# A change to a kernel

A Trainium2 kernel in raw Bass. Each change is traced through the code before it is run; then its result is given, and at the end why.

## The inputs

From the reference program:

~~~python
D_MODEL = 1024
BATCH = 1
SEQ = 512
DEPTH = 1
MIX_WIDTH = D_MODEL
POOL_WIDTH = D_MODEL // 4
POOL_WINDOWS = (2, 4, 8, 16)
POOL_GROUP = POOL_WIDTH // len(POOL_WINDOWS)
HEAD_DIM = 64
ATTN_WIDTH = MIX_WIDTH - POOL_WIDTH
N_HEADS = ATTN_WIDTH // HEAD_DIM
DILATED_CONFIGS = ((128, 1), (512, 4), (2048, 16))
BLOCK = 128
ROPE_THETA = 10000.0
IN_WIDTH = POOL_WIDTH + 3 * ATTN_WIDTH
_FF_RAW = -(-8 * D_MODEL // 3)
D_FF = ((_FF_RAW + 255) // 256) * 256
EPS = 1e-6
CHUNK = 64
Q_BLOCK = 128
H_DIFF = 4
H_FOX = 6
H_CHUNK = 6
N_PREV_CHUNKS = 8
REL_CLIP = 128
D_FF_2 = 2816
CONV_WIDTH = 3
PLE_DIM = 256
NEG_INF = -1e30
W_DIFF = H_DIFF * HEAD_DIM
W_FOX = H_FOX * HEAD_DIM
W_CHUNK = H_CHUNK * HEAD_DIM
MIX_WIDTH_2 = W_DIFF + W_FOX + W_CHUNK
IN_SIZES = (W_DIFF,) * 5 + (W_FOX,) * 3 + (H_FOX,) + (W_CHUNK,) * 3
IN_COLS = sum(IN_SIZES)
IN_SPLITS = tuple(int(c) for c in np.cumsum(IN_SIZES)[:-1])
_drawn_inputs = setup_inputs
def setup_inputs(seed=0):
    out = dict(first_inputs(seed))
    for name, value in second_inputs(seed + 1).items():
        if name != "x":
            out[name + "_2"] = value
    return out
def setup_inputs(seed=0):
    import zlib
    import numpy as np
    out = dict(_drawn_inputs(seed))
    spreads = {}
    factors = {'qk_gain_2': 3.888,
     'lam_params_2': 8.0,
     'subln_gain_2': 5.3,
     'rel_bias_2': 8.0,
     'conv_b_2': 6.306,
     'ln_ple_2': 38.568,
     'ln_ffn_2': 3.699}
    for name, (base, spread) in spreads.items():
        noise = np.random.default_rng([zlib.crc32(name.encode()), seed]).standard_normal(out[name].shape)
        drawn = base * np.exp(spread * noise) if base else spread * noise
        out[name] = __import__('jax').numpy.asarray(drawn.astype(out[name].dtype))
    for name, factor in factors.items():
        out[name] = (out[name] * factor).astype(out[name].dtype)
    return out
~~~

## The kernel

This version passes the check below. Parts that the changes do not touch are left out, as marked.

~~~python
from contextlib import ExitStack
import numpy as np
import concourse.bass as bass
from concourse import mybir
P = 128
S = 512
T = S // P
D = 1024
KB = D // P
FF = 2816
MT = FF // P
HD = 64
EPS = 1e-6
ROOT = 1.0 / 32
CW = 256
RB = 2
# ... lines 17 to 34 left out
PAIRS = 6
NPROB = 4
FALLING = (3, 2, 1, 0)
POOL_PARTS = 4
OUT_ORDER = ((1, 2, 0, 3), (1, 2, 3, 0))
# ... lines 40 to 90 left out
class Slots:
# ... lines 92 to 101 left out
    def add(self, n, *steps):
        self.at.setdefault(n, []).extend(steps)
    def in_order(self):
        return [s for n in sorted(self.at) for s in sorted(self.at[n], key=self.rank)]
def mixer_plan(chunks, units, diff_maps, tables, outs, late):
    slots, first = Slots({k for k, chunk in enumerate(chunks) if chunk[0] == "d"}), {}
    n = loads = 0
    def low_parts(load, n, shared):
        for i, later in enumerate((0, 0) if shared else (0, 1, 2, 2)):
            slots.add(n + later, ("split_lo", load, i))
        if shared:
            slots.add(n + 1, ("split_rest", load, 1))
    for k, chunk in enumerate(chunks):
        first[k] = n
        if k == 0 and diff_maps:
            for i, tile in enumerate(FIRST_TILES):
                slots.add(n + i, ("proj", 0) + tile)
            n, loads = n + 2 * T, 2
            for i in range(2):
                slots.add(n - 2, ("split", 2, i))
            for i in range(2):
                slots.add(n - 2, ("split_lo", 2, i))
            slots.add(n - 2, ("split_rest", 2, 1))
            continue
        for half in range(1 if chunk[0] == "pool" else 2):
            loads += 1
            for i in range(2):
                slots.add(n + i, ("split", loads, i))
            low_parts(loads, n, diff_maps and loads >= 12)
# ... lines 131 to 140 left out
    for k, chunk in enumerate(chunks):
# ... lines 142 to 151 left out
        for t in range(T):
# ... lines 153 to 157 left out
            slots.add(n + {"d": 2, "fox": 1, "chk": 1}.get(kind, 0), ("rows", k, t))
# ... lines 159 to 162 left out
        if kind in ATTENDED:
            queries = n + {"d": 3, "fox": 2, "chk": 2}.get(kind, 1)
            keys = queries + (kind == "d")
            slots.add(queries, ("turn", k, 0))
            slots.add(keys, ("turn", k, 1))
            ready[maps_of(chunk)[0] // 2] = keys + (4 if chunk == ("fox", 0) else 2)
    at = -1
    for n, (m, t) in enumerate(units):
        at = max(at + 1, ready[m // 2])
        slots.add(at, ("S", m, t))
        for step in tables.get(n, ()):
# ... lines 174 to 189 left out
    for j in range(2):
        for k in range(RB):
            slots.add(first[8 + j] + 4 + 2 * k if diff_maps else end - 4 + 2 * j + k, ("out_rows", j, k))
        slots.add(end, ("split", loads + 1, j))
        if diff_maps:
            slots.add(end, ("split_lo", loads + 1, j))
        else:
            slots.add(end + 1 + j, ("split_rest", loads + 1, j))
    if diff_maps:
        slots.add(end, ("split_rest", loads + 1, 1))
    for i, n in enumerate(outs):
        slots.add(end + n, ("out", i // 2, i % 2))
    steps = slots.in_order()
    for step, mark in late:
        steps.insert(steps.index(mark) if mark in steps else len(steps), step)
    return steps
def block1_plan():
    chunks = [("qkv", p) for p in range(PAIRS)]
# ... lines 208 to 222 left out
class Counts:
    def __init__(self, steps, base):
        self.of, self.n = {}, dict(base)
        for s in steps:
# ... lines 227 to 230 left out
            if kind == "rows" or kind == "poolproj" and s[3] == POOL_PARTS - 1:
                self.n["bank"] += 1
            if kind in ("turn", "PV", "PVd", "mixT", "decay", "poolmix"):
                self.n["shared"] += 1
            if kind in ("turn", "S", "sum", "E", "N", "N2", "mix", "PV", "out_rows"):
# ... lines 236 to 238 left out
            if kind == "turn" and s[2] == 0:
                self.n["queries"] += 1
def two_blocks_kernel(nc, A, out):
    chunks1, units1, steps1 = block1_plan()
    chunks2, units2, steps2 = block2_plan()
    counted = dict.fromkeys(("product", "bank", "shared", "turned", "turn", "queries", "S", "sum", "E", "N", "N2", "mix", "PV",
                             "combine", "out_rows"), 0)
    n1 = Counts(steps1, counted)
    N_OUT, N_DOWN, N_UP = D // (RB * P), MT // RB, 2 * (MT // 2)
    N_ROWS = N_OUT - 2
    C_OUT1 = 2 * PAIRS + 1
    C_UP1 = C_OUT1 + N_OUT
    C_DOWN1 = C_UP1 + 4
    C_MIX2 = C_DOWN1 + N_DOWN
    C_OUT2 = C_MIX2 + 2 * len(chunks2)
    C_UP2 = C_OUT2 + N_OUT
# ... lines 255 to 259 left out
    G_UP1 = G_OUT1 + T * N_OUT
# ... lines 261 to 264 left out
    G_UP2 = G_OUT2 + T * N_OUT
# ... lines 266 to 270 left out
    mixers = []
    for b, (cnt, steps, chunks, units, c0, norm) in enumerate(((n1, steps1, chunks1, units1, 0, 0),
                                                               (n2, steps2, chunks2, units2, C_MIX2, 2))):
        m = Mixer()
        m.b, m.cnt, m.steps, m.chunks, m.c0, m.norm = b, cnt, steps, chunks, c0, norm
        m.c_out = (C_OUT1, C_OUT2)[b]
        m.g_out = cnt.n["product"] - 2 * T
        m.unit = {s[1:]: cnt.of[s]["S"] for s in steps if s[0] == "S"}
        m.chunk_of_map = {map_: k for k, c in enumerate(chunks) if c[0] in ATTENDED for map_ in maps_of(c)}
        m.loads, m.load_at, m.consumed, m.bank_free, m.work_free, m.ring_at = [], {}, [], {}, {}, {}
        bank_free, work_free = {}, 0
        for k, chunk in enumerate(chunks):
            for half in range(1 if chunk[0] == "pool" else 2):
                m.load_at[k, half] = len(m.loads)
                m.loads.append((k, KH * half, KB if chunk[0] == "pool" else KH))
                last = ("poolproj", k, 1, POOL_PARTS - 1) if chunk[0] == "pool" else ("proj", k, half, T - 1)
                m.consumed.append(cnt.of[last]["product"] + 1)
            for t in range(2 if chunk[0] == "pool" else T):
                m.bank_free[k, t] = bank_free.get(t)
                bank_free[t] = cnt.of[("poolproj", k, t, POOL_PARTS - 1) if chunk[0] == "pool" else ("rows", k, t)]["bank"] + 1
            m.work_free[k] = work_free
            if chunk[0] in ATTENDED:
                work_free = cnt.of["turn", k, 1]["shared"] + 1
                m.ring_at[k] = len(m.ring_at)
        m.bank_end = bank_free
        m.values_hi = {}
        for s in steps:
# ... lines 298 to 300 left out
        for s in steps:
# ... lines 302 to 305 left out
        for key, u in m.unit.items():
            m.buffer_free[key] = turned.get(u - NPROB)
        m.mixed_free = {m.unit[2 * s[1], s[2]] + NPROB: cnt.of[s]["mix"] + 1 for s in steps if s[0] == "mix"}
# ... lines 309 to 316 left out
        takers = [s for s in steps if s[0] in ("S", "T", "T2", "turn", "PV", "PVd", "mixT", "decay", "poolmix")]
        m.bank, m.returned, given = {}, {}, []
        for s in steps:
            if s[0] in ("S", "T", "T2", "turn", "PV", "PVd", "mixT", "decay", "poolmix"):
# ... lines 321 to 326 left out
        m.bank_last = {m.bank[s]: given[n] for n, s in enumerate(takers)}
        m.first_rows = cnt.of["out", 0, T - 1]["product"] + 1 - m.g_out
        mixers.append(m)
    dmas = [1] * C_END
    for m in mixers:
        for n, (k, kb0, kbs) in enumerate(m.loads):
# ... lines 333 to 335 left out
    def more_dmas(b, slot):
        first = (C_UP1, C_UP2)[b]
        c = first + (slot - first) % 2
        return raw_count(c) - (8 * c + 16 - 8 * (c % 2))
    def turn_of(mx, k, key):
        base = 6 * (mx.ring_at[k] % 2) + key
# ... lines 342 to 347 stand in the diff
    def value_pair(mx, k):
        return {"qkv": 0, "fox": 0, "chk": 3}[mx.chunks[k][0]] + mx.chunks[k][1]
    def pair_map(mx, pair):
        return 8 * mx.b + 2 * pair
    def table_of_map(m):
        return 6 + m // 2 if m < 8 else None if m < 14 else m - 14
# ... lines 354 to 360 left out
    with ExitStack() as ctx:
        def sb(name, shape, dt=F32):
            return ctx.enter_context(nc.sbuf_tensor(name, shape, dt))
        def sem(name):
            return ctx.enter_context(nc.semaphore(name))
# ... lines 366 to 419 left out
        w_sum = [at(f"w_sum{i}", kib, [P, KH, P]) for i, kib in enumerate((56, 58, 104, 106))]
        p1, p35, p5 = (at(name, kib, [P, 2, HALF]) for name, kib in (("p1", 88), ("p35", 90), ("p5", 92)))
        t_sums = [at(f"t_sum{i}", 20 + 4 * i, [P, KH, HALF]) for i in range(4)]
        t_hi = [at(f"t_hi{i}", kib, [P, KH, HALF], F32R) for i, kib in enumerate((60, 68, 76))]
        t_lo = [at(f"t_lo{i}", kib, [P, KH, HALF], F32R) for i, kib in enumerate((64, 72, 84))]
        t3_lo = at("t3_lo", 88, [P, KH, HALF], F32R)
        t4_hi = at("t4_hi", 98.5, [P, KH, HALF], F32R)
        t4_lo = [at(f"t4_lo{i}", kib, [P, KH // 2, HALF], F32R) for i, kib in enumerate((96, 106))]
# ... lines 428 to 431 left out
        out_hi = [[at(f"out_hi{b}{j}", kib, [P, RB, S], F32R) for j, kib in enumerate(((24, 58), (24, 20))[b])] for b in range(2)]
        out_lo = [[at(f"out_lo{b}{j}", kib, [P, RB, S], F32R) for j, kib in enumerate(((66, 62), (28, 36))[b])] for b in range(2)]
        tmp = at("tmp", 48, [P, S])
        prob = at("prob", 50, [P, NPROB, S])
        ring = at("ring", 58, [P, 12, S], F32R)
# ... lines 437 to 480 left out
        dve_chain = sem("dve_chain")
        bank_read = sem("bank_read")
        sq_done = sem("sq_done")
        ss_done = sem("ss_done")
        rs_done = sem("rs_done")
        v_hi_done = sem("v_hi_done")
# ... lines 487 to 493 stand in the diff
        exp_done = sem("exp_done")
        rden_done = sem("rden_done")
        normed = sem("normed")
        ratio_done = sem("ratio_done")
        mixed = sem("mixed")
# ... lines 499 to 567 left out
        def gate_pieces(j, t):
            return [(i, at_, wide, G_GATE + T * j + t + (1 if at_ == 0 else 2))
                    for i, (c, t2, at_, wide) in enumerate(GATE_PIECES) if j == 2 * c + 1 and t == t2]
# ... lines 571 to 615 left out
        def by_tiles(rows):
            return rows.rearrange("p k (t n) -> p t k n", n=P)
# ... lines 618 to 623 left out
        def projection_weights(mx, n):
            k, kb0, kbs = mx.loads[n]
            slot, wide = (mx.c0 + n) % 2, width(mx.chunks[k])
            return [w[:, slot, 0:kbs * wide].rearrange("p (k n) -> p k n", n=wide) for w in (w_raw, w_hi, w_lo)]
        def load_piece(mx, n, piece, pieces):
            k, kb0, kbs = mx.loads[n] if n < len(mx.loads) else (None, 0, 0)
            size = (kbs * width(mx.chunks[k]) if n < len(mx.loads) else CHUNK) // pieces
# ... lines 631 to 636 left out
        def turn_scale(mx, g, rows):
            if mx.b == 0:
                return 1.0 if g else 0.125
            return gcol[rows, g:g + 1]
        def head_rows(j):
            return slice(HD * j, HD * j + HD), slice(HD * (1 - j), HD * (1 - j) + HD)
        def source_rows(src, j):
            at_ = 2 * OUT_ORDER[src[1]][j] if isinstance(src, tuple) else 2 * j
# ... lines 645 to 657 left out
        def _(sp):
            def load(c, slot, src, rows=False, first=False):
                if not first:
                    sp.wait_ge(lo_done, 4 * (c - 1))
                dst = (by_rows if rows else by_cols)(slot)[0]
                sp.dma_start(dst, src).then_inc(raw_in[slot], 16)
            def cols(w, col):
                return w.rearrange("(k p) n -> p k n", p=P)[:, :, bass.ds(col, CW)]
            def rows(w):
                return w.rearrange("(j k p) n -> j p k n", p=P, k=RB)
            def row_chunks(w, c0, slots_free=((), ())):
                n = w.shape[0] // (RB * P)
                odd = n % 2
                for sem_, value in slots_free[0]:
                    sp.wait_ge(sem_, value)
                if odd:
                    load(c0, c0 % 2, rows(w)[0], rows=True)
                for sem_, value in slots_free[1]:
                    sp.wait_ge(sem_, value)
# ... lines 677 to 685 stand in the diff
                    load(c0 + 2 * i + 1, (c0 + 1) % 2, cols(w, CW * i + FF))
                gate, val = by_cols(GATE_SLOT)[0], by_cols(VAL_SLOT)[0]
                sp.wait_ge(lo_done, 4 * (c0 + 2 * WHOLE - 1))
                for half in range(2):
                    ks = slice(KH * half, KH * half + KH)
                    sp.dma_start(gate[:, ks, :], cols(w, CW * WHOLE)[:, ks, :]).then_inc(raw_gate[half], 16)
                sp.wait_ge(lo_done, 4 * (c0 + 2 * WHOLE))
                sp.dma_start(val, cols(w, CW * WHOLE + FF)).then_inc(raw_val, 16)
                with sp.Fori(1, N_MIXED) as q:
                    for half, (sem_, value) in enumerate(((gate_w_sums, 4 * q), (gate_w_lo, gate_pieces_done(q - 1, 2)))):
                        ks = slice(KH * half, KH * half + KH)
                        sp.wait_ge(sem_, value)
                        sp.dma_start(gate[:, ks, :], cols(w, CW * q + CW * WHOLE)[:, ks, :]).then_inc(raw_gate[half], 16)
                    sp.wait_ge(val_w_lo, 4 * q)
                    sp.dma_start(val, cols(w, CW * q + (CW * WHOLE + FF))).then_inc(raw_val, 16)
            def blocks(gate, up):
                for i in range(2):
                    for e, w in enumerate((gate, up)):
                        load(C_UP1 + 2 * i + e, (C_UP1 + e) % 2, cols(w, CW * i))
                for e, w in enumerate((gate, up)):
                    sp.wait_ge(lo_done, 4 * (C_UP1 + e + 3))
                    sp.dma_start(by_cols((C_UP1 + e) % 2)[0], cols(w, 2 * CW)).then_inc(raw_block[e], 16)
                with sp.Fori(1, N_BLOCK // 2) as i:
                    for e, w in enumerate((gate, up)):
                        sp.wait_ge(piece_lo, round_done(2 * i + (e - 2)))
                        sp.wait_ge(w_sums, 8 * i + (4 * e - 4))
                        sp.dma_start(by_cols((C_UP1 + e) % 2)[0], cols(w, CW * i + 2 * CW)).then_inc(raw_block[e], 16)
            def load_projection(mx, n):
                c, (k, kb0, kbs) = mx.c0 + n, mx.loads[n]
                w = A["w_in_2" if mx.b else "w_in"][0].rearrange("(k p) n -> p k n", p=P)[:, kb0:kb0 + kbs, :]
                dst = projection_weights(mx, n)[0]
                if c >= 2:
                    sp.wait_ge(lo_done, 4 * (c - 1))
                at_ = 0
# ... lines 720 to 725 stand in the diff
                return bass.AP(a.tensor, a.offset, [[0, P], [1, n]])
            for t in range(T):
                sp.dma_start(x[:, t, :], A["x"][0, P * t:P * t + P, :]).then_inc(x_in[t], 16)
                if t == 1:
                    load_projection(mixers[0], 0)
            load_projection(mixers[0], 1)
            const(rope_cos[:, :, :], A["rope_cos"])
            const(rope_sin[:, :, :], A["rope_sin"])
            const(log_count[:, :], A["log_count"])
            const(lam_in[:, :, :, :], bcast(A["lam_params_2"], 4 * HD).rearrange("p (a b d) -> p a b d", a=2, b=2))
            for half in range(2):
                feat = slice(HD * half, HD * half + HD)
                const(gcol[feat, 0:6], A["qk_gain_2"][0].rearrange("n d -> d n"), allow_slow_non_contiguous=True)
                const(gcol[feat, 6:7], A["subln_gain_2"].rearrange("n d -> d n"), allow_slow_non_contiguous=True)
# ... lines 740 to 754 stand in the diff
            w = A["w_ple_gate_2"][0].rearrange("(k p) n -> p k n", p=P)
            for j in range(GATE_LOADS):
                (c, half), slot = divmod(j, 2), (C_GATE + j) % 2
                sp.wait_ge(lo_done, 4 * (C_GATE + j - 1))
                sp.dma_start(gate_weights(slot)[0], w[:, KH * half:KH * half + KH, 512 * c:512 * c + 512])\
                    .then_inc(raw_in[slot], 16)
            o = out[0].rearrange("(t p) n -> t p n", p=P)
            for i, (c, t, at_, wide) in enumerate(GATE_PIECES):
                col = slice(512 * c + at_, 512 * c + at_ + wide)
                sp.wait_ge(final_done, i + 1)
                sp.dma_start(o[t, :, col], x[:, t, col]).then_inc(out_in_dram, 16)
            sp.wait_ge(out_in_dram, 16 * len(GATE_PIECES))
        @block.gpsimd
        def _(pool):
            chain = [0]
            def link(ins):
                chain[0] += 1
                ins.then_inc(pool_chain, 1)
# ... lines 773 to 806 left out
            def mixer(mx):
                for s in mx.steps:
                    kind, of = s[0], mx.cnt.of[s]
                    if kind == "split_lo":
# ... lines 811 to 818 left out
                    elif kind == "zeros":
                        pool.wait_ge(h_turned, T * (mx.norm + 1))
                        pool.wait_ge(x_squared, T * (mx.norm + 1))
                        for half in range(2):
                            for i in range(2):
                                ins = pool.memset(ring[:, 6 * half + 3 * i + 2, :].bitcast(F32), 0.0)
                        ins.then_inc(zeros_set, 1)
# ... lines 826 to 839 left out
                    elif kind == "table":
                        i = s[1]
                        last = max(mx.unit[m, 0] for m in range(20) if table_of_map(m) == i - 2)
                        pool.wait_ge(biased, last + 1)
# ... lines 844 to 873 left out
            def first_weights():
                pool.wait_ge(lo_done, 2)
                for piece in (2, 3):
                    weights_lo(mixers[0], 0, piece)
# ... lines 878 to 891 left out
            def block_sums(j, e, first=False):
                s1, s2, s3, s4 = (s[:, :, :] for s in w_sum)
                a11, a21, a12, a22 = (block_of(name, e) for name in ("A11", "A21", "A12", "A22"))
                def of_load(ins):
                    return ins.then_inc(w_sums, 1)
# ... lines 897 to 925 left out
            mixer(mixers[0])
# ... lines 927 to 950 left out
            mixer(mixers[1])
# ... lines 952 to 966 left out
        def _(act):
            of_block = [0]
            def split_hi(c, slot, quarter, free):
# ... lines 970 to 975 left out
                act.activation(w_hi[:, slot, q], w_raw[:, slot, q], ACT.Copy).then_inc(hi_done, 1)
            def projection_hi(mx, n, piece):
# ... lines 978 to 985 left out
                act.activation(w_hi[:, slot, q], w_raw[:, slot, q], ACT.Copy).then_inc(hi_done, 2)
# ... lines 987 to 991 left out
            def norm(b, post, g_y, hooks):
                for kind, t in norm_steps(b):
# ... lines 994 to 1006 left out
                    elif kind == "turned":
                        act.wait_ge(h_turned, n + 1)
                        act.activation(h_hi[:, :, P * t:P * t + P], turned_rows(b, t), ACT.Copy).then_inc(h_hi_done, 1)
                    elif kind == "hook" and t < len(hooks):
                        hooks[t]()
            def values_hi(mx, k, t):
# ... lines 1013 to 1016 left out
                act.activation(values(mx, k, t)[0], value_columns(t), ACT.Copy).then_inc(v_hi_done, 1)
            def mixer(mx):
                of_block[0] = mx.b
                for s in mx.steps:
# ... lines 1021 to 1031 left out
                    elif kind == "turn":
                        k, j = s[1], s[2]
                        (col, tiles, g), bank = turn_of(mx, k, j), mx.bank[s]
                        if ring_free(mx, k):
                            act.wait_ge(scores_done, ring_free(mx, k))
                        act.wait_ge(shared_filled, of["shared"] + 1)
                        for i in range(2):
# ... lines 1039 to 1050 stand in the diff
                        total = den[:, u % 8:u % 8 + 1]
                        if mx.b and s[1] < 8 and s[1] % 2 == 0:
                            col = sum_column(s[1] // 2, s[2])
                            total = den_d[:, col:col + 1]
                        act.wait_ge(biased, u + 1)
                        act.activation(p, p, ACT.Exp, bias=neg_max[:, u % 8:u % 8 + 1], scale=-1.0,
                                       accum_out=total).then_inc(exp_done, 1)
                    elif kind == "T":
# ... lines 1059 to 1062 left out
                        act.activation(pt_hi[:, mx.pt_set[m], t:4 * t + 1:3, :],
                                       ps[:, mx.bank[s], 0:P * (t + 1)].rearrange("p (j n) -> p j n", n=P), ACT.Copy)\
                            .then_inc(pt_hi_done, 1)
                    elif kind == "T2":
# ... lines 1067 to 1070 left out
                        act.activation(prob_td[h // 2][:, h % 2, td_blocks(t), :],
                                       ps[:, mx.bank[s], 0:P * (t + 1)].rearrange("p (j n) -> p j n", n=P), ACT.Copy)\
                            .then_inc(pt_hi_done, 1)
                    elif kind == "PV":
                        act.wait_ge(shared_filled, of["shared"] + 1)
                        act.activation(tmp[0:HD, :], ps[HD:P, mx.bank[s], :], ACT.Copy).then_inc(pv_low_done, 1)
                    elif kind == "out_rows":
                        j, k, c = s[1], s[2], OUT_ORDER[mx.b][s[1]]
# ... lines 1079 to 1082 left out
                        act.activation(out_hi[mx.b][j][:, k, :], mixT[:, RB * c + k, :], ACT.Copy).then_inc(out_hi_done, 1)
# ... lines 1084 to 1096 left out
                    elif kind == "decay":
                        act.wait_ge(ft_zeroed, 1)
                        act.wait_ge(shared_filled, of["shared"] + 1)
                        act.activation(ft[0:6, :], ps[0:6, mx.bank[s], :], ACT.Copy).then_inc(ft_hi_done, 1)
            def row_products(src, n, c0, g0, ready, start=0, used=0, last_ready=()):
                def rows_hi(j, slot):
                    act.activation(st_hi[:, slot, :, :], source_rows(src, j), ACT.Copy).then_inc(st_hi_done, 1)
# ... lines 1104 to 1129 left out
            def projection_load(n):
                def hook():
                    for piece in range(2):
                        projection_hi(mixers[1], n, piece)
                return hook
            def first_rows_hi():
                act.activation(st_hi[:, 0, :, :], hid[:, 0:RB, :], ACT.Copy).then_inc(st_hi_done, 1)
            def block_swiglu():
                def hi(name, e):
                    act.activation(piece(w_hi, name, e), piece_source(name, e), ACT.Copy).then_inc(piece_hi, 1)
                def turned_hi(n):
                    act.activation(turned_sum(n)[0], t_sums[n - 1][:, :, :], ACT.Copy).then_inc(t_hi_done, 1)
                def copy(dst, name, e):
                    act.activation(dst[:, e, :], acc(name, e), ACT.Copy).then_inc(part_copied, 1)
# ... lines 1144 to 1190 left out
                def period(p, e, last=False):
# ... lines 1192 to 1196 left out
                    if last:
# ... lines 1198 to 1203 left out
                    if last:
# ... lines 1205 to 1215 left out
                    if last:
# ... lines 1217 to 1224 left out
                    if last:
# ... lines 1226 to 1232 left out
                    if not last:
# ... lines 1234 to 1239 left out
                period(N_BLOCK - 2, 0, last=True)
                act.wait_ge(part_done, parts_done(N_BLOCK - 1, 3))
            def conv_swiglu(c0, g0, hid0):
# ... lines 1243 to 1248 left out
                def hi(name):
                    act.activation(gate_piece(w_hi, name), gate_source(name), ACT.Copy).then_inc(gate_w_hi, 1)
                def val_hi(q):
                    act.activation(w_hi[:, VAL_SLOT, val_quarter(q)], w_raw[:, VAL_SLOT, val_quarter(q)], ACT.Copy)\
                        .then_inc(val_w_hi, 1)
                def turned_hi(n):
                    act.wait_ge(t_sum2, n)
                    act.activation(t4_hi[:, :, :] if n == 4 else turned_sum2(n)[0], t_sums[n - 1][:, :, :], ACT.Copy).then_inc(t_hi_done2, 1)
                def copy(dst, name, e):
                    act.activation(dst[:, :], gate_acc(name, e), ACT.Copy).then_inc(gate_copied, 1)
                def whole_pair(i):
                    for q in range(4 if i else 0):
                        split_hi(2 * i + (c0 + 1), (c0 + 1) % 2, q, 4 * i + g0)
                    if i == 0:
                        act.wait_ge(small_turned, 1)
                        act.activation(pT[:, :, :], ps[:, 4:6, :], ACT.Copy).then_inc(pT_done, 1)
# ... lines 1265 to 1292 left out
                def mixed_pair(q, e, first=False, last=False):
# ... lines 1294 to 1296 left out
                    if not first:
                        act.wait_ge(gate_part, SEVEN * q)
                        act.activation(ps[:, 1, TOK1], gate_acc("A", 1 - e), ACT.Copy).then_inc(gate_rest, 1)
# ... lines 1300 to 1366 left out
                act.activation(ps[:, 1, TOK1], gate_acc("A", 1), ACT.Copy).then_inc(gate_rest, 1)
# ... lines 1368 to 1391 left out
            def small_rows():
                weights_hi(C_PP, G_PP - T + 2)()
                act.activation(st_hi[:, 1, :, :], pT[:, :, :], ACT.Copy).then_inc(st_hi_done, 1)
# ... lines 1395 to 1410 left out
        def _(dve):
            chain = [0]
            def link(ins):
                chain[0] += 1
                ins.then_inc(dve_chain, 1)
                dve.wait_ge(dve_chain, chain[0])
            def split_lo(c, slot, quarter):
# ... lines 1418 to 1478 left out
            def rows_of_projection(mx, s):
# ... lines 1480 to 1503 left out
                else:
# ... lines 1505 to 1508 left out
                    ins = dve.tensor_tensor(heads_of(work[:, t, :]), heads_of(bank[:, 0:CW]),
                                            qk_rs[:, r % 4, :].rearrange("p (h o) -> p h o", o=1)
                                            .to_broadcast([P, 4, HD]), ALU.mult)
                    if kind == "d":
                        ins.then_inc(bank_read, 1)
# ... lines 1514 to 1516 left out
            def lower_parts(mx, s, of):
                key, bank = s[2], mx.bank[s]
                col, tiles, g = turn_of(mx, s[1], key)
                dve.wait_ge(zeros_set, mx.b + 1)
                for i, tile in enumerate(tiles):
                    rows, others = head_rows(i)
                    dve.wait_ge(turn_hi_done, 2 * of["turn"] + i + 1)
                    low = ring[others, tile, :] if key else ring[rows, tile + 2, :]
                    ins = dve.scalar_tensor_tensor(out=low, in0=ps[rows, bank, :],
                                                   scalar=turn_scale(mx, g, rows), in1=ring[rows, tile, :].bitcast(F32),
                                                   op0=ALU.mult, op1=ALU.subtract)
                ins.then_inc(shared_read, 1)
# ... lines 1529 to 1566 left out
            def mixer(mx):
# ... lines 1568 to 1733 left out
                    dve.tensor_tensor(sums_to(p, e, 0, TOK2), acc("A", e), p35[:, e, :], ALU.add).then_inc(sum_done, 1)
# ... lines 1735 to 1773 left out
                    dve.tensor_tensor(sums_to(p, e, 1, TOK2), acc("A", e), p5[:, e, :], ALU.add).then_inc(sum_done, 1)
# ... lines 1775 to 1786 left out
                    dve.tensor_tensor(hid_row(p + 4, TOK1), acc("A", e), early_gate, ALU.mult)\
# ... lines 1788 to 1797 left out
                dve.tensor_tensor(hid_row(p + 3, TOK2), acc("A", 1), p35[:, 1, :], ALU.add).then_inc(sum_done, 1)
                gated(p)
                dve.wait_ge(part_done, parts_done(p, 2))
                dve.tensor_tensor(hid_row(p + 4, TOK2), acc("A", 1), p5[:, 1, :], ALU.add).then_inc(sum_done, 1)
                late_gated(p).then_inc(late_gate_read, 1)
                dve.wait_ge(part_done, parts_done(p, 3))
                dve.tensor_tensor(hid_row(p + 4, TOK1), acc("A", 1), early_gate, ALU.mult).then_inc(hid_done, 1)
            def conv_swiglu(c0, g0, st0):
# ... lines 1806 to 1833 left out
                def turned_lo(n):
                    dve.wait_ge(t_hi_done2, n)
                    if n == 4:
                        for i, low in enumerate(t4_lo):
                            ks = slice(2 * i, 2 * i + 2)
                            ins = dve.tensor_tensor(low[:, :, :], t_sums[3][:, ks, :], t4_hi[:, ks, :].bitcast(F32), ALU.subtract)
                        ins.then_inc(t_lo_done2, 1)
# ... lines 1841 to 1843 left out
                def token_sum(n):
# ... lines 1845 to 1852 left out
                    ins = dve.tensor_tensor(t, t, more[1], ALU.add)
                    if len(less) > 1:
                        link(ins)
                        ins = dve.tensor_tensor(t, t, less[1], ALU.subtract)
                    ins.then_inc(t_sum2, 1)
                def whole_pair(i):
# ... lines 1859 to 1873 left out
                    else:
                        for n, name in enumerate(("A11", "S1", "A12", "S4")):
# ... lines 1876 to 1889 left out
                def mixed_pair(q, e, first=False, last=False):
                    i = q + WHOLE
                    if last:
# ... lines 1893 to 1912 left out
                    if last:
                        for quarter in range(4):
                            split_lo(C_DOWN2, C_DOWN2 % 2, quarter)
                    else:
                        for n, name in enumerate(("A11", "S1", "A12")):
# ... lines 1918 to 1928 left out
                mixed_pair(N_MIXED - 1, 1, last=True)
# ... lines 1930 to 1932 left out
            def first_weights():
                dve.wait_ge(hi_done, 2)
                q = load_piece(mixers[0], 0, 0, 2)
                dve.tensor_tensor(w_lo[:, 0, q], w_raw[:, 0, q], w_hi[:, 0, q].bitcast(F32), ALU.subtract).then_inc(lo_done, 2)
            norm(0, False, 0, [first_weights])
            mixer(mixers[0])
            dve.wait_ge(shared_read, n1.n["shared"])
            dve.wait_ge(lo_done, 4 * (C_OUT1 + 2))
            row_products((mixT, 0), N_OUT, C_OUT1, G_OUT1, 0, start=2)
# ... lines 1942 to 1945 left out
            norm(2, True, G_MIX2 - T, [projection_lo(mixers[1], 0), lambda: None], projection_lo(mixers[1], 1))
            mixer(mixers[1])
            dve.wait_ge(shared_read, n2.n["shared"])
            dve.wait_ge(lo_done, 4 * (C_OUT2 + 2))
            row_products((mixT, 1), N_OUT, C_OUT2, G_OUT2, N_ROWS + N_DOWN, start=2)
# ... lines 1951 to 1960 left out
            for j in range(GATE_LOADS):
                for t in range(T):
                    if j + 1 < GATE_LOADS:
                        split_lo(C_GATE + j + 1, (C_GATE + j + 1) % 2, t)
# ... lines 1965 to 1971 left out
        def _(pe):
            def products(out_, pairs, first=True, last=True):
                for n, (s_hi, s_lo, m_hi, m_lo) in enumerate(pairs):
                    pe.matmul(out_, s_hi, m_hi, start=first and n == 0, stop=False, skip_group_check=True)
                    pe.matmul(out_, s_hi, m_lo, start=False, stop=False, skip_group_check=True)
                    mm = pe.matmul(out_, s_lo, m_hi, start=False, stop=last and n == len(pairs) - 1,
                                   skip_group_check=True)
                return mm
            def turn(b, t):
# ... lines 1981 to 1985 left out
            def turn_ahead(b, t):
                for t2 in ((), (2,), (3,), ())[t]:
                    turn(b, t2)
# ... lines 1989 to 2021 left out
            def mixer(mx):
                for s in mx.steps:
                    kind, of = s[0], mx.cnt.of[s]
                    if kind == "proj":
                        k, half, t = s[1:]
                        n = mx.load_at[k, half]
                        if (k, half, t, mx.b) == (0, 0, 0, 0):
                            turn(0, 0)
                            turn(0, 1)
                        if k == 0 and mx.b == 1 and (half, t) in ((1, 1), (0, 2)):
                            turn(mx.norm, 3 - half)
# ... lines 2033 to 2054 left out
                    elif kind == "poolproj":
# ... lines 2056 to 2063 left out
                        mm = products(ps[:, m, :], [(hi[:, i, col], lo[:, i, col], h_hi[:, i, :], h_lo[:, i, :])
                                                    for i in range(per * part, per * part + per)],
                                      first=part == 0, last=part == POOL_PARTS - 1)
                        if part == POOL_PARTS - 1:
                            mm.then_inc(products_done, 1)
                    elif kind == "out":
# ... lines 2070 to 2072 left out
                        def ready(k, half):
                            if t == 0:
                                pe.wait_ge(lo_done, 4 * (mx.c_out + j) + 2 * k + half + 1)
# ... lines 2076 to 2080 left out
                        row_tile(t, out_hi[mx.b][j], out_lo[mx.b][j], (mx.c_out + j) % 2, j == 0, False,
                                 ready, j == 0).then_inc(products_done, 1)
                    elif kind == "turn":
                        k, j = s[1], s[2]
                        col, tiles, g = turn_of(mx, k, j)
                        pe.wait_ge(bank_read, mx.cnt.of["rows", k, T - 1]["bank"] + 1)
# ... lines 2087 to 2108 left out
                                               tri[:, :] if j == t else ones[:, :], start=j == 0, stop=j == t,
                                               skip_group_check=True)
                        mm.then_inc(shared_filled, 1)
                    elif kind == "S":
                        m, t = s[1:]
                        k, tile = mx.chunk_of_map[m], tile_of_map(mx, m)
# ... lines 2115 to 2121 stand in the diff
                        bank, own = ps[:, own_bank(mx, s), keys], slice(P * t, P * t + P)
                        if fox:
                            pe.matmul(bank, nid[:, m - 8:m - 7].to_broadcast([P, P]), ft[:, keys], start=True, stop=False)
                        pe.matmul(bank, ring[:, tile, own], ring[:, tile + 1, keys], start=not fox, stop=False)
                        pe.matmul(bank, ring[:, tile + 2, own], ring[:, tile + 1, keys], start=False, stop=True)\
                            .then_inc(scores_done, 1)
# ... lines 2128 to 2138 left out
                    elif kind == "PV":
                        m = s[1]
                        pair, hh = (m - 8 * mx.b) // 2, m % 2
                        pe.wait_ge(bank_read, mx.cnt.of["rows", mx.chunk_of_map[m], T - 1]["bank"] + 1)
# ... lines 2143 to 2151 left out
                    elif kind == "PVd":
                        pe.wait_ge(bank_read, mx.cnt.of["rows", mx.chunks.index(("dv",)), T - 1]["bank"] + 1)
# ... lines 2154 to 2163 left out
            def row_tile(t, rows_hi, rows_lo, slot, first, last, ready=None, by_halves=False):
                _, hi, lo = by_rows(slot)
                tok = slice(P * t, P * t + P)
                for n in range(2 * RB):
# ... lines 2168 to 2176 left out
                    mm = pe.matmul(bank, rows_lo[:, k, tok], hi[:, k, col], start=False,
                                   stop=last and k == RB - 1, skip_group_check=True)
                return mm
            def row_products(n, c0, st0, b, start=0, order=range(T), bank_waits={}, between={}):
                def chunk(j, jslot, first=False):
# ... lines 2182 to 2184 left out
                    for t in (order if first else range(T)):
                        if first:
                            if t in between:
                                between[t]()
                            for s, v in bank_waits.get(t, ()):
# ... lines 2190 to 2195 left out
                for late, t in LAST_TILES:
# ... lines 2197 to 2202 left out
                    if late and t >= 2:
                        turn(b, t - 2)
                    row_tile(t, st_hi[:, j % 2], st_lo[:, j % 2], (c0 + j) % 2, False, late == 1, ready)\
                        .then_inc(products_done, 1)
            def up_products(c0, b, gate_read, gate0, hid0, small_turns=None):
                def of_half(which, m, half):
                    _, hi, lo = by_cols((c0 + which) % 2)
                    tok, col = slice(256 * half, 256 * half + 256), slice(P * m, P * m + P)
                    for q in range(4):
                        if m == 0 and half == 0:
                            pe.wait_ge(lo_done, 4 * (c0 + which) + q + 1)
                        mm = products(ps[:, 2 * which + m, tok],
                                      [(hi[:, k, col], lo[:, k, col], h_hi[:, k, tok], h_lo[:, k, tok])
                                       for k in (2 * q, 2 * q + 1)], first=q == 0, last=q == 3)
# ... lines 2217 to 2227 left out
                for which in range(2):
                    for m in range(2):
                        of_half(which, m, 0)
                        if which == 1 and m == 0:
                            turn(b, 2)
                            turn(b, 3)
# ... lines 2234 to 2241 left out
            def part(bank, name, e, rows_hi, rows_lo, first, count):
                pe.wait_ge(piece_lo, count)
                hi, lo = piece(w_hi, name, e), piece(w_lo, name, e)
                products(bank, [(hi[:, k, :], lo[:, k, :], rows_hi[:, k, :], rows_lo[:, k, :]) for k in range(KH)],
                         first=first, last=True).then_inc(part_done, 1)
# ... lines 2247 to 2285 left out
            def gate_part_of(name, e, bank, rows_hi, rows_lo, first, count):
# ... lines 2287 to 2289 left out
                products(gate_acc(bank, e), [(hi[:, k, :], lo[:, k, :], rows_hi[:, k, :], low[k]) for k in range(KH)],
                         first=first, last=True).then_inc(gate_part, 1)
            def mixed_pair(q, e, first=False, last=False):
# ... lines 2293 to 2317 left out
                for half in range(2):
                    mm = products(ps[:, 3, :], [(hi[:, k, P:CW], lo[:, k, P:CW], h_hi[:, k, :], h_lo[:, k, :])
                                                for k in range(KH * half, KH * half + KH)], first=half == 0, last=half == 1)
                    if half:
                        mm.then_inc(val_part, 1)
                    if half == (0 if last else 1):
# ... lines 2324 to 2327 left out
            def mixed_products():
# ... lines 2329 to 2332 left out
                mixed_pair(N_MIXED - 1, 1, last=True)
# ... lines 2334 to 2351 left out
            mixer(mixers[0])
            row_products(N_OUT, C_OUT1, 0, 1, start=2)
# ... lines 2354 to 2358 left out
            mixer(mixers[1])
            row_products(N_OUT, C_OUT2, N_ROWS + N_DOWN, 3, start=2)
# ... lines 2361 to 2423 left out
    arrays, A = {}, {}
    for name, a in given.items():
        arrays[f"in_{name}_dram"] = a
        A[name] = nc.dram_tensor(f"in_{name}_dram", a.shape, mybir.dt.from_np(a.dtype), kind="ExternalInput").ap()
# ... lines 2428 to 2431 left out
~~~

## The check

Each version is built for the chip and then run in the instruction-level simulator with its race detector on. The run must end, and the outputs must be finite and agree with the reference within bounds. A version can fail by a data race, a semaphore race, a deadlock, NaN or inf, wrong values, a read of memory that it has not written, or a refusal by the build. The simulator fills memory that was never written with NaN and refuses most reads of bytes that still belong to an earlier tile. The race detector takes semaphore waits and drains, with what follows from them, as order. Queue order serves between TensorE's matmuls and transposes, except in the row-tile case below; on another engine it does not order a compute instruction's write after an earlier compute instruction's read, whatever the distance. It also counts as data races, when nothing orders them, two engines on one PSUM bank and 32-partition quadrant, reads included; two matmuls from different row tiles of one tiling mode into one bank and quadrant; and two Pool instructions in which different Q7 cores both read or both write the same 16 partitions, the cores being counted from each operand's start partition. A wait on an engine's compute instruction covers its earlier compute instructions. Most reads of SBUF or PSUM bytes last written under another tensor's name are refused, padding included.

## Change 1, to the kernel above

~~~diff
--- before.py
+++ after.py
@@ -342,6 +342,8 @@
         return P * key, (base, base + 3), {"qkv": 0, "d": 0, "fox": 2, "chk": 4}[mx.chunks[k][0]] + key
     def tile_of_map(mx, m):
         return 6 * (mx.ring_at[mx.chunk_of_map[m]] % 2) + 3 * (m % 2)
+    def queries_copied(mx, k):
+        return 32 * (PAIRS // 2 * mx.b + mx.ring_at[k] // 2 + 1)
     def ring_free(mx, k):
         earlier = [j for j, at_ in mx.ring_at.items() if at_ == mx.ring_at[k] - 2]
         return mx.unit[maps_of(mx.chunks[earlier[0]])[1], 0] + 1 if earlier else 0
@@ -487,7 +489,7 @@
         shared_filled = sem("shared_filled")
         shared_read = sem("shared_read")
         turn_hi_done = sem("turn_hi_done")
-        queries_copied = sem("queries_copied")
+        queries_in = [sem("queries_in0"), sem("queries_in1")]
         zeros_set = sem("zeros_set")
         scores_done = sem("scores_done")
         biased = sem("biased")
@@ -677,9 +679,8 @@
                 with sp.Fori(0, n // 2) as i:
                     for s in range(2):
                         load(2 * i + (c0 + odd + s), (c0 + odd + s) % 2, rows(w)[2 * i + (odd + s)], rows=True)
-            def out_chunks(w, c0, b):
-                for j, c in enumerate(OUT_ORDER[b]):
-                    load(c0 + j, (c0 + j) % 2, rows(w)[c], rows=True)
+            def out_chunk(w, mx, j):
+                load(mx.c_out + j, (mx.c_out + j) % 2, rows(w)[OUT_ORDER[mx.b][j]], rows=True)
             def mixed_pairs(w, c0):
                 for i in range(WHOLE):
                     load(c0 + 2 * i, c0 % 2, cols(w, CW * i))
@@ -720,6 +721,24 @@
                 for col, wide in columns(mx.chunks[k]):
                     sp.dma_start(dst[:, :, at_:at_ + wide], w[:, :, col:col + wide]).then_inc(raw_in[c % 2], 16)
                     at_ += wide
+            def copy_queries(mx, k):
+                sp.wait_ge(turn_hi_done, 2 * (mx.cnt.of["turn", k, 0]["turn"] + 1))
+                for i, tile in enumerate(turn_of(mx, k, 0)[1]):
+                    rows, others = head_rows(i)
+                    sp.dma_start(ring[others, tile, :].bitcast(F32), ring[rows, tile, :].bitcast(F32)).then_inc(queries_in[mx.ring_at[k] % 2], 16)
+            def mixer(mx, n, w_out):
+                last = {s[1]: i for i, s in enumerate(mx.steps) if s[0] in ("split_lo", "split_rest")}
+                for i, s in enumerate(mx.steps):
+                    if s[0] == "turn" and s[2] == 0:
+                        copy_queries(mx, s[1])
+                    while n < len(mx.loads) + 2 and last.get(n - 2, 0) <= i:
+                        if n < len(mx.loads):
+                            load_projection(mx, n)
+                        else:
+                            out_chunk(w_out, mx, n - len(mx.loads))
+                        n += 1
+                for j in range(2, N_OUT):
+                    out_chunk(w_out, mx, j)
             def const(dst, src, **kw):
                 sp.dma_start(dst, src, **kw).then_inc(const_in, 16)
             def bcast(a, n):
@@ -740,15 +759,11 @@
             const(gate_bias[:, :], bcast(A["fgate_bias_2"], 6))
             const(pool_inv[:, :, :], A["pool_inv"])
             const(pool_gain[:, :], A["pool_scale"][0].rearrange("(m p) -> p m", p=P), allow_slow_non_contiguous=True)
-            for n in range(2, len(mixers[0].loads)):
-                load_projection(mixers[0], n)
-            out_chunks(A["w_out"][0], C_OUT1, 0)
+            mixer(mixers[0], 2, A["w_out"][0])
             blocks(A["w_gate"][0], A["w_up"][0])
             row_chunks(A["w_down"][0], C_DOWN1,
                        [[(piece_lo, round_done(N_BLOCK - 2 + e)), (w_sums, 4 * (N_BLOCK - 1 + e))] for e in range(2)])
-            for n in range(len(mixers[1].loads)):
-                load_projection(mixers[1], n)
-            out_chunks(A["w_out_2"][0], C_OUT2, 1)
+            mixer(mixers[1], 0, A["w_out_2"][0])
             mixed_pairs(A["w_up_2"][0], C_UP2)
             row_chunks(A["w_down_2"][0], C_DOWN2, [[(gate_w_lo, gate_pieces_done(N_MIXED - 1, 3))], [(val_w_lo, 4 * N_MIXED)]])
             load(C_PP, C_PP % 2, rows(A["w_ple_proj_2"][0])[0], rows=True)
@@ -1039,12 +1054,6 @@
                             rows = head_rows(i)[0]
                             act.activation(ring[rows, tiles[i], :], ps[rows, bank, :], ACT.Copy,
                                            scale=turn_scale(mx, g, rows)).then_inc(turn_hi_done, 1)
-                        if j == 0:
-                            act.wait_ge(turn_hi_done, 2 * (of["turn"] + 1))
-                            for i in range(2):
-                                rows, others = head_rows(i)
-                                ins = act.activation(ring[others, tiles[i], :], ring[rows, tiles[i], :].bitcast(F32), ACT.Copy)
-                            ins.then_inc(queries_copied, 1)
                     elif kind == "exp" or kind == "S" and not (mx.b and s[1] < 8):
                         u, kn = mx.unit[s[1:]], P * (s[2] + 1)
                         p = prob[:, u % NPROB, 0:kn]
@@ -2115,7 +2124,7 @@
                         fox = mx.b == 1 and 8 <= m < 14
                         if t == T - 1:
                             pe.wait_ge(shared_read, mx.cnt.of["turn", k, 1]["shared"] + 1)
-                            pe.wait_ge(queries_copied, mx.cnt.of["turn", k, 0]["queries"] + 1)
+                            pe.wait_ge(queries_in[mx.ring_at[k] % 2], queries_copied(mx, k))
                             if fox:
                                 pe.wait_ge(shared_read, mx.cnt.of["decay",]["shared"] + 1)
                         keys = slice(0, P * (t + 1))
~~~

### Trace

1. The hunks, in order.
 - New helper `queries_copied(mx, k)`: a semaphore target of 32 × (3·b + ring_at // 2 + 1).
 - Semaphore `queries_copied` becomes the pair `queries_in[0..1]`, chosen by `ring_at % 2`.
 - `out_chunks` becomes `out_chunk(w, mx, j)`; it touches w_raw slots, `raw_in` and `lo_done`.
 - SP gains `copy_queries` (two SBUF to SBUF DMAs within ring tiles base and base+3) and `mixer` (loads interleaved with the copies in step order).
 - The two SP load sequences are replaced by `mixer(...)`, starting at n=2 and n=0.
 - ACT loses its self-wait on `turn_hi_done` and its two copies.
 - PE's wait in "S" at `t == T - 1` changes to `queries_in`.

2. Names and count. `turn_of(...)[1]` is `(base, base + 3)` and `head_rows(i)` returns (rows, others), so `copy_queries` covers the same bytes as the removed ACT pair: i=0 moves partitions 0-63 of tile base to 64-127; i=1 moves 64-127 of tile base+3 to 0-63. The semaphore total grows by one. Printed users of the old name are all changed; left-out lines could hold another, which stays unjudged.

3. Semaphore targets. Each copy posts 2 × 16 = 32. Block 1 has PAIRS = 6 ring positions: parity 0 gets positions 0, 2, 4 with targets 32, 64, 96, and parity 1 the same. Block 2 position 0 wants 32·(3+0+1) = 128 on parity 0, which is 96 + 32. Position 1 wants 128 on parity 1. Position 9 (20 maps make ten pairs) wants 32·(3+4+1) = 256 on parity 1, and that is 96 + 5·32 = 256. The counts close.

4. Can increments of position r+2 meet the wait for r? The Trainium skill warns that DMAs in flight on one semaphore can fill each other's count. Within one position the wait is for the full sum of both DMAs, so a partial fill cannot satisfy it. For r+2, SP first waits `turn_hi_done` at `2 * (... ["turn"] + 1)`. ACT's activation for that turn waits `scores_done` at `ring_free`, the `(maps[1], 0)` unit of position r. PE reaches that unit only past its wait on `queries_in` for r. So r's wait is satisfied before r+2's DMA is issued. Positions r and r+1 use different semaphores. Across blocks, `ring_free` is 0 for block 2 positions 0 and 1, but ACT waits `shared_filled` for the turn, from a PE instruction queued after all block 1 scores and their waits. No semaphore race.

5. Source of the copy. Lines: `act.activation(ring[rows, tiles[i], :], ...).then_inc(turn_hi_done, 1)` twice per turn. With turn index q the two give 2q+1 and 2q+2, and SP waits 2(q+1) = 2q+2, so both have completed. First turn: q=0, wait 2. Only this turn sequence is printed as incrementing that semaphore, and DVE relies on `2 * of["turn"] + i + 1` over the same numbering. The read sees written bytes.

6. Destination, write after read. Earlier readers of ring[others, tile] are PE's score matmuls of position r-2. They complete before `scores_done`, which ACT waited on before its activation, and SP inherits that through `turn_hi_done`. For block 2's first positions, the bytes at 58 to 82 KiB had other tenants (`w_sum`, `t_hi`, `out_hi`). The old ACT copy had no wait beyond ACT's state at this point plus the same `turn_hi_done`; SP's DMA starts from that state, so every order the ACT copy had, the DMA has.

7. Does anything else touch the destination concurrently? DVE `lower_parts` with key 0 writes `ring[rows, tile + 2, :]` and only reads `ring[rows, tile, :]`. With key 1, base+1 and base+4 are the tiles, with low parts in others of those. Pool's zeros go to tiles 2, 5, 8 and 11. None is tile 0, 3, 6 or 9. DMA and DVE both read ring[rows, tile], which is no conflict.

8. After the DMA. PE reads `ring[:, tile, own]` over 128 partitions. `pe.wait_ge(queries_in[...], ...)` sits under `t == T - 1`; is a smaller t reached first? FALLING is (3, 2, 1, 0), and ACT's freeing unit `(map, 0)` agrees with t falling. The unit list is left out, but the old wait stood at this same point and guarded the same bytes. The next ACT write of ring[rows, tile], which the DMA reads, waits `scores_done`, behind PE's wait on the full DMA sum. Later tenants such as `out_hi[0][1]` at 58 KiB need order after PE's reads of tile 0, and those follow the DMA's completion. Closed.

9. What went with ACT's removed block? The self-wait on `turn_hi_done` ordered ACT's reads of its own activations for the copies. The copies are gone. DVE still waits each activation before reading the PSUM bank, and only then increments `shared_read`, so the bank's return still covers ACT's reads.

10. Legality. Both sides are bitcast to F32, so no cast happens; the Trainium skill says a cast needs the GpSimd queue and a float32r destination always counts as one. The bitcast avoids that. SBUF to SBUF from SP is a plain copy, dim 0 alone carries partitions (64 rows of 512 contiguous floats), and source and destination are disjoint. PE then reads as F32R bytes written by an F32 DMA. The bits are those ACT rounded into F32R. The kernel already feeds F32-bitcast memset bytes of tile+2 to the same matmul. A builder rule specific to DMA producers is not supported by anything printed.

11. Load order on SP, block 1. Twelve qkv halves plus one more load fit `C_OUT1 = 2 * PAIRS + 1` = 13. The plan's `loads` counter runs 1 to 13 in the loop, then `loads + 1` = 14, so split steps name loads 1 to 14. At i=0 `last.get(0, 0)` = 0 and load 2 is issued. Load 3 waits for the last low step of load 1, a middle load 8 for that of load 6, and out chunk 1 (n=14) for that of load 12. All keys exist, so the while loop ends at n = 15. Then j = 2, 3 follow. Each of the 15 + 2 chunks is loaded once in the old order, and `load` keeps `4 * (c - 1)`.

12. Block 2. n starts at 0; keys -2, -1, 0, 1 are absent, give 0, and loads 0 to 3 are issued at i=0. Loads 0 and 1 have their low parts in the norm (`projection_lo(mixers[1], 0)` and `1`), before any mixer step. The first chunk sets `loads` to 2, the others bring it to 2·len, and the tail names 2·len + 1. The last key needed is 2·len - 1, present.

13. Deadlock: SP is in order, so can a copy wait hold back a load the turn needs? A turn at step i needs steps before i. A load n split before i would have to be issued by then, that is, load n-2's last low step must come before i. In `low_parts` low steps lie at n to n+2 of the load's own slot, and the split of the load two later is a further two halves on. The advance per half is in left-out lines, but "proj" runs T tiles per half, so two halves clear that span. The other way, load n waits low parts at steps up to i, needing only turns before i, whose copies SP already issued. Sorted steps give induction without a cycle. Out chunks 2 and 3 serve `row_products(... start=2)`, after the mixer; the plan's "out" steps use chunks 0 and 1 only.

14. Does `blocks` or a later wait change? They follow the same loads, with copies finished or waited on by PE. No change.

15. Weighing. No fault was found. The riskiest new access is the DMA write of `ring[others, tile, :]`, closed before it by `turn_hi_done` carrying `scores_done`, and after it by PE's `queries_in` wait for the full 32 per position. The remaining doubts are a builder rule on F32R producers and the left-out slot spacing. The forecast is a pass.

Verdict before the run: it passes the check (chance of passing: 87 in 100).

### Result

The version passed the check.

## Why change 1 passed

A near version deadlocked:

~~~text
DeadlockException: Deadlock detected!
simulate(): machine quiescent with 37 timeline(s) still parked — deadlock:
  core 0 I-1969: parked on SemWait { wait: SyncWait { sync_type: semaphore, id: 121, ant_name: Some("raw_in1"), wait_mode: sem_ge_imm, wait_value: Some(304), wait_reg: None }, receive_overhead_ns: 4 }
  core 0 I-206: parked on SemWait { wait: SyncWait { sync_type: semaphore, id: 145, ant_name: Some("turn_hi_done"), wait_mode: sem_ge_imm, wait_value: Some(22), wait_reg: None }, receive_overhead_ns: 0 }
[cut]
~~~

From that version to this one:

~~~diff
--- before.py
+++ after.py
@@ -680,7 +680,6 @@
                     for s in range(2):
                         load(2 * i + (c0 + odd + s), (c0 + odd + s) % 2, rows(w)[2 * i + (odd + s)], rows=True)
-            def out_chunks(w, c0, b):
-                for j, c in enumerate(OUT_ORDER[b]):
-                    load(c0 + j, (c0 + j) % 2, rows(w)[c], rows=True)
+            def out_chunk(w, mx, j):
+                load(mx.c_out + j, (mx.c_out + j) % 2, rows(w)[OUT_ORDER[mx.b][j]], rows=True)
             def mixed_pairs(w, c0):
                 for i in range(WHOLE):
@@ -728,12 +727,17 @@
                     rows, others = head_rows(i)
                     sp.dma_start(ring[others, tile, :].bitcast(F32), ring[rows, tile, :].bitcast(F32)).then_inc(queries_in[mx.ring_at[k] % 2], 16)
-            def mixer(mx, n):
+            def mixer(mx, n, w_out):
                 last = {s[1]: i for i, s in enumerate(mx.steps) if s[0] in ("split_lo", "split_rest")}
                 for i, s in enumerate(mx.steps):
                     if s[0] == "turn" and s[2] == 0:
                         copy_queries(mx, s[1])
-                    while n < len(mx.loads) and last.get(n - 2, 0) <= i:
-                        load_projection(mx, n)
+                    while n < len(mx.loads) + 2 and last.get(n - 2, 0) <= i:
+                        if n < len(mx.loads):
+                            load_projection(mx, n)
+                        else:
+                            out_chunk(w_out, mx, n - len(mx.loads))
                         n += 1
+                for j in range(2, N_OUT):
+                    out_chunk(w_out, mx, j)
             def const(dst, src, **kw):
                 sp.dma_start(dst, src, **kw).then_inc(const_in, 16)
@@ -756,11 +760,9 @@
             const(pool_inv[:, :, :], A["pool_inv"])
             const(pool_gain[:, :], A["pool_scale"][0].rearrange("(m p) -> p m", p=P), allow_slow_non_contiguous=True)
-            mixer(mixers[0], 2)
-            out_chunks(A["w_out"][0], C_OUT1, 0)
+            mixer(mixers[0], 2, A["w_out"][0])
             blocks(A["w_gate"][0], A["w_up"][0])
             row_chunks(A["w_down"][0], C_DOWN1,
                        [[(piece_lo, round_done(N_BLOCK - 2 + e)), (w_sums, 4 * (N_BLOCK - 1 + e))] for e in range(2)])
-            mixer(mixers[1], 0)
-            out_chunks(A["w_out_2"][0], C_OUT2, 1)
+            mixer(mixers[1], 0, A["w_out_2"][0])
             mixed_pairs(A["w_up_2"][0], C_UP2)
             row_chunks(A["w_down_2"][0], C_DOWN2, [[(gate_w_lo, gate_pieces_done(N_MIXED - 1, 3))], [(val_w_lo, 4 * N_MIXED)]])
~~~

The fragile place is the one in-order SP queue, which now holds both weight loads and query copies. A copy parks SP on `turn_hi_done` until ACT has done that turn. Every load whose split stands before that turn in `mx.steps` must therefore already be issued.

The plan splits more than projection loads. In block 1 label 13 is `C_OUT1`, the first out chunk, and the tail label `loads + 1` is 14. The near `mixer` stopped at `len(mx.loads)` = 13, and `out_chunks` came after every copy. Its message fits: 22 = 2 × (10 + 1) is the query turn of ring position 5, the last of block 1. Chunk 13 uses `raw_in1`, and 304 = 6 × 48 + 16, if each of six odd projection loads is three DMAs. Likely I-206 is SP's copy and I-1969 a split of chunk 13; the engines are not named. ACT then waits for a load queued behind SP's copy, and SP waits for ACT's turn.

Here `while n < len(mx.loads) + 2 and last.get(n - 2, 0) <= i` issues both early out chunks as soon as the low parts of load n - 2 have been passed. Chunks 2 and 3 may follow all copies, since the plan's "out" steps take only chunks 0 and 1. The rule comes from the code and the message.

On a chip. No chip run of this version is shown, and a pass in the simulator leaves that open.

The trace in hindsight. The forecast was right. Step 13 decided it: it asked whether a copy can hold back a load, and argued by step order in both directions. Step 11 supplied the needed count, labels 1 to 14 and the loop ending at n = 15, so the out chunks are covered. Step 13 rested on the left-out advance per half ("two halves clear that span"), and steps 6 and 8 leaned on the old copy's place and the left-out unit list. The pass settles the slot spacing and the builder doubt about F32R bytes written by a DMA. Step 15 ranked the ring write as riskiest; the near run shows that the SP queue order was the sharper risk.

To carry over. When semaphore-waiting copies join a queue that also issues loads, list every load consumed before each copy's producer, including those of the next phase that the plan splits early, and check that each is issued before that copy.
